# A change to a kernel

A Trainium2 kernel in Tile for eight cores. Each change is traced through the code before it is run; then its result is given, and at the end why.

## The inputs

From the reference program:

~~~python
D_MODEL = 1024
BATCH = 1
SEQ = 1024
DEPTH = 2
N_MIXERS = 4
PLE_DIM = 256
D_FF = 4 * D_MODEL
NORM_EPS = 1e-6
A_HEADS = 8
A_DV = D_MODEL // A_HEADS
A_DQK = A_DV // 2
A_CHUNK = 128
A_SPLITS = (A_HEADS * A_DQK, A_HEADS * A_DQK, D_MODEL, D_MODEL, A_HEADS, A_HEADS)
B_HEADS = 8
B_DK = 128
B_DV = D_MODEL // B_HEADS
B_FDIM = B_HEADS * B_DK
B_CHUNK = 16
B_SPLITS = (B_FDIM, B_FDIM, D_MODEL, D_MODEL)
C_HALF = 2 * D_MODEL
C_GROUPS = 8
C_GROUP_W = C_HALF // C_GROUPS
C_CHUNK = 128
D_RNN = D_MODEL
D_BLOCK_W = 256
D_BLOCKS = D_RNN // D_BLOCK_W
D_CONV = 4
RG_C = 8.0
kernel_name = 'hybrid_mlstm_hgrn2_gmlp_rglru_trunk'
~~~

The reference program's inputs, by name, type and shape, before any split over the cores:

~~~text
x: bfloat16 [1, 1024, 1024]
p: bfloat16 [2, 1, 1024, 256]
norm_gains: bfloat16 [2, 5, 1024]
mlp_w_up: bfloat16 [2, 1024, 4096]
mlp_w_down: bfloat16 [2, 4096, 1024]
ple_w_up: bfloat16 [2, 256, 1024]
ple_w_gate: bfloat16 [2, 1024, 1024]
a_w_in: bfloat16 [1, 1024, 3088]
a_ig_bias: bfloat16 [1, 8]
a_fg_bias: bfloat16 [1, 8]
a_head_gain: bfloat16 [1, 8, 128]
a_w_out: bfloat16 [1, 1024, 1024]
b_w_in: bfloat16 [1, 1024, 4096]
b_lower_bound: bfloat16 [2, 1024]
b_head_gain: bfloat16 [1, 8, 128]
b_w_out: bfloat16 [1, 1024, 1024]
c_w_in: bfloat16 [0, 1024, 4096]
c_ln_gain: bfloat16 [0, 2048]
c_ln_bias: bfloat16 [0, 2048]
c_spatial_w: bfloat16 [0, 8, 128, 128]
c_spatial_b: bfloat16 [0, 8, 128]
c_w_out: bfloat16 [0, 2048, 1024]
d_w_in: bfloat16 [0, 1024, 2048]
d_conv_w: bfloat16 [0, 4, 1024]
d_conv_b: bfloat16 [0, 1024]
d_w_a: bfloat16 [0, 4, 256, 256]
d_b_a: bfloat16 [0, 1024]
d_w_x: bfloat16 [0, 4, 256, 256]
d_b_x: bfloat16 [0, 1024]
d_lambda: bfloat16 [0, 1024]
d_w_out: bfloat16 [0, 1024, 1024]
~~~

## The kernel

This version passes the check below. Parts that the changes do not touch are left out, as marked.

~~~python
import numpy as np
import ml_dtypes
import concourse.bass as bass
import concourse.tile as tile
from concourse import mybir
from concourse.kernels.custom_comms.mesh import tile_mesh_allgather_device
from concourse.libnrt import PhysicalAddress, get_dma_mask_from_physical, logical_to_physical_core_id
AF = mybir.ActivationFunctionType
OP = mybir.AluOpType
AX = mybir.AxisListType
BF = mybir.dt.bfloat16
F32 = mybir.dt.float32
ALL = ("core_a", "core_b", "hbm")
EPS = 1e-6
RG = [list(range(8))]
def input_shard_spec():
    return {
        "x": (None, ALL, None),
        "p": (None, None, ALL, None),
        "mlp_w_up": (None, None, "hbm"),
        "mlp_w_down": (None, "hbm", None),
    }
# ... lines 23 to 54 left out
def kernel(tc, ins, outs):
    nc = tc.nc
    out = outs[0]
    V, S, G, PE = nc.vector, nc.scalar, nc.gpsimd, nc.tensor
    cst = _consts()
    cA = np.concatenate([cst["ident"], cst["maskneg"]], axis=1).astype(ml_dtypes.bfloat16)
    cB = np.concatenate([cst["lm"], cst["lu"], cst["low"]], axis=1).astype(ml_dtypes.bfloat16)
    cadram = nc.inline_tensor(cA, "cst_a")
    cbdram = nc.inline_tensor(cB, "cst_b")
    delta = np.zeros((8, 8, 128), np.float32)
    selhp = np.zeros((8, 4, 128), np.float32)
    for h in range(8):
        delta[h, h] = 1.0
        selhp[h, h // 2, (h % 2) * 64 : (h % 2) * 64 + 64] = 1.0
    f8 = np.concatenate([np.eye(8), np.ones((8, 128))], axis=1).astype(np.float32)
    f8dram = nc.inline_tensor(f8, "cst_f8")
    b8c = np.concatenate([delta.reshape(8, 1024), selhp.reshape(8, 512)], axis=1).astype(ml_dtypes.bfloat16)
    b8dram = nc.inline_tensor(b8c, "cst_b8")
    rkdram = nc.inline_tensor(_rank_table(), "cst_rank")
# ... lines 74 to 76 left out
    with ctx:
        cp = ctx.enter_context(tc.sbuf_pool(name="cp", bufs=1))
# ... lines 79 to 82 left out
        def bank(dtype=F32, name="bk"):
            n = 512 if dtype == F32 else 1024
            return pp.tile([128, n], dtype, name=name, tag="bk")
        def act(shape, dtype, tag, bufs=1):
            return ap_.tile(shape, dtype, name=tag, tag=tag, bufs=bufs)
        def mm(out_, lhsT, rhs, start, stop, skip=False):
            return PE.matmul(out_, lhsT, rhs, start=start, stop=stop, skip_group_check=skip)
        from concourse.mybir import DependencyInfo, DependencyClass, DependencyReason
        S.preload_act_table_set("natural_log_exp_and_others")
        gr = cp.tile([80, 128], BF, name="gr")
        hr = cp.tile([16, 128], BF, name="hr")
        nc.sync.dma_start(out=gr[:], in_=ins["norm_gains"][:, :, :].rearrange("l n (k c) -> (l n k) c", c=128))
        c_a = cp.tile([128, 256], BF, name="c_a")
        nc.sync.dma_start(out=c_a[:], in_=cadram[:, :])
        ident, maskneg = c_a[:, 0:128], c_a[:, 128:256]
        xt = act([128, 1024], BF, "b5")
        nc.sync.dma_start(out=xt[:], in_=ins["x"][0])
        c_b = cp.tile([128, cB.shape[1]], BF, name="c_b")
        lm, lu = c_b[:, 0:1024], c_b[:, 1024:1152]
        low = c_b[:, 1152:1408].rearrange("p (l t) -> p l t", l=4)
        c8 = cp.tile([8, f8.shape[1]], F32, name="c8")
        id8, ones8 = c8[:, 0:8], c8[:, 8:136]
        cb8 = cp.tile([8, b8c.shape[1]], BF, name="cb8")
        delta_t = cb8[:, 0:1024].rearrange("p (h t) -> p h t", h=8)
        selhp_t = cb8[:, 1024:1536].rearrange("p (h t) -> p h t", h=4)
        S.dma_start(out=hr[0:8, :], in_=ins["a_head_gain"][0])
        S.dma_start(out=hr[8:16, :], in_=ins["b_head_gain"][0])
        gb = cp.tile([8, 2], BF, name="gb")
        S.dma_start(out=gb[:, 0:1], in_=ins["a_ig_bias"][0:1, :].rearrange("a h -> h a"))
        S.dma_start(out=gb[:, 1:2], in_=ins["a_fg_bias"][0:1, :].rearrange("a h -> h a"))
        G.dma_start(out=c8[:], in_=f8dram[:, :])
        G.dma_start(out=cb8[:], in_=b8dram[:, :])
        rk = cp.tile([128, 24], F32, name="rk")
        G.dma_start(out=rk[:], in_=rkdram[bass.ds(pid, 1), :, :].rearrange("a p c -> (a p) c"))
# ... lines 117 to 121 left out
        LIM = 3
        def wdma(out_, in_):
            d = nc.sync.dma_start(out=out_, in_=in_)
            if len(wq) >= LIM:
                tc.add_manual_dep(d.ins, wq[-LIM].name, DependencyInfo(DependencyClass.Sync, DependencyReason.DATA), reason="dma window")
            wq.append(d.ins)
        def slab_cols(w, c0, n=512):
            t = wp.tile([128, 4096], BF, name="w", tag="w")
            v = t[:, 0 : 8 * n].rearrange("p (k n) -> p k n", k=8)
            src = w.rearrange("(k p) n -> p k n", p=128)
            for k in range(0, 8, 2):
                wdma(v[:, k : k + 2], src[:, k : k + 2, c0 : c0 + n])
            return v
        def slab_rows(w, r0, nk=4):
            t = wp.tile([128, 4096], BF, name="w", tag="w")
            v = t[:, 0 : nk * 1024].rearrange("p (k n) -> p k n", k=nk)
            src = w[r0 : r0 + nk * 128, :].rearrange("(k p) n -> p k n", p=128)
            for k in range(nk):
                wdma(v[:, k : k + 1], src[:, k : k + 1])
            return v
        ones = cp.tile([128, 128], BF, name="ones")
        V.memset(ones[:], 1.0)
        epsc = cp.tile([128, 2], F32, name="epsc")
        V.memset(epsc[:, 0:1], EPS)
        V.memset(epsc[:, 1:2], EPS * EPS**0.5)
        wz = cp.tile([128, 512], BF, name="wz")
        V.memset(wz[:], 0.0)
        dmy = pd.tile([128, 512], F32, name="dmy", tag="dmy")
        def warm(n, src):
            for _ in range(n):
                PE.matmul(dmy[:, 0 : src.shape[-1]], ones[:], src, start=True, stop=True, skip_group_check=True)
        hT = act([128, 8, 128], F32, "hT")
        warm(9, wz[:])
        gps = bank(BF, "gps")
        PE.transpose(gps[:, 0:80], gr[0:80, :], ident[0:80, 0:80])
        gT = cp.tile([128, 96], F32, name="gT")
        V.tensor_copy(gT[:, 0:80], gps[:, 0:80])
        xps = bank(BF, "xps")
        xv = xps[:].rearrange("p (k t) -> p k t", k=8)
        for k in range(8):
            PE.transpose(xv[:, k], xt[:, k * 128 : (k + 1) * 128], ident)
        PE.transpose(gps[:, 96:112], hr[:], ident[0:16, 0:16])
        V.tensor_copy(gT[:, 80:96], gps[:, 96:112])
        gprod = cp.tile([128, 48], F32, name="gprod")
        NEXT = {(0, 1): (0, 2), (0, 4): (1, 0), (1, 1): (1, 2)}
# ... lines 167 to 171 left out
        def gain(l, n):
            return gT[:, (l * 5 + n) * 8 : (l * 5 + n) * 8 + 8]
        def after(a, b):
            tc.add_manual_dep(a.ins, b.ins.name, DependencyInfo(DependencyClass.NoSync, DependencyReason.DATA), reason="order")
        def bc(ap2, n):
            return ap2.unsqueeze(2).to_broadcast([ap2.shape[0], ap2.shape[1], n])
        def bm(ap2, m):
            return ap2.unsqueeze(1).to_broadcast([ap2.shape[0], m, ap2.shape[1]])
        def sumsq(sq3, nk, out_):
            for k in range(nk):
                mm(out_, ones[:], sq3[:, k], k == 0, k == nk - 1)
        def rsq(out_, in_, scale, bias, tmp):
            if bias is None:
                S.activation(tmp, in_, AF.Ln, scale=scale)
            else:
                S.activation(tmp, in_, AF.Ln, bias=bias, scale=scale)
            S.activation(out_, tmp, AF.Exp, scale=-0.5)
        def hsq(want_rt, src=None):
# ... lines 190 to 194 left out
            if want_rt:
                for k in range(8):
                    mm(ss[:, 128:129], sq[:, k], ones[:, 0:1], k == 0, k == 7)
            return ss
        def rnorm(ss, want_rt=True):
            t1 = act([128, 129], F32, "rbt")
            r = act([128, 129], F32, "rb")
            S.activation(t1[:], ss[:, 0:129], AF.Ln, bias=epsc[:, 0:1], scale=1.0 / 1024)
            S.activation(r[:], t1[:], AF.Exp, scale=-0.5)
            return r[:, 0:128], r[:, 128:129]
        def proj_T(hg, slab, bk, j0=0):
            for half in range(2):
                for m in range(4):
                    for k in range(4 * half, 4 * half + 4):
                        mm(bk[:, m * 128 : (m + 1) * 128], slab[:, k, (j0 + m) * 128 : (j0 + m + 1) * 128], hg[:, k],
                           k == 0 and m == 0, k == 7 and m == 3, skip=True)
        def proj_tok(hg, slab, bk, n=512):
            for k in range(8):
                mm(bk[:, 0:n], hg[:, k], slab[:, k, 0:n], k == 0, k == 7)
        def v4(b):
            return b[:].rearrange("p (m t) -> p m t", m=4)
        def hgold(l, n):
            g = act([128, 8, 128], BF, "hgold")
            nxt = NEXT.get((l, n))
            for a in (0, 4):
                if nxt is None:
                    G.tensor_copy(g[:, a : a + 4], hT[:, a : a + 4])
                else:
                    G.tensor_tensor(g[:, a : a + 4], hT[:, a : a + 4], bc(gain(*nxt)[:, a : a + 4], 128), OP.mult)
            return g
        def finish(l, n, old, yg, ygg, ss, mk_yg=None, q2=None):
            t1 = act([128, 128], F32, "pnt")
            r = act([128, 128], BF, "pnr")
# ... lines 228 to 251 left out
            return hg
        def postnorm(bks, l, n, old, q2=None, fill=None):
            gg = gpo.get((l, n))
            sq = act([128, 8, 128], BF, "sqh")
# ... lines 256 to 267 left out
            def mk_yg(i):
                sl = slice(4 * i, 4 * i + 4)
                return V.tensor_tensor(yg[:, sl], v4(bks[i]), bc(gain(l, n)[:, sl], 128), OP.mult)
            return finish(l, n, old, yg, ygg, ss, mk_yg if gg is not None else None, q2)
        def sigmoid_steps(e, out_):
            V.tensor_scalar(e, e, 1e18, None, OP.min)
            S.activation(e, e, AF.Ln, bias=1.0)
            S.activation(out_, e, AF.Exp, scale=-1.0)
        def w_out_proj(yT, w):
            bks = [bank(name="wo0"), bank(name="wo1")]
            sl = [slab_cols(w, 512 * i) for i in range(2)]
            for half in range(2):
                for i in range(2):
                    for m in range(4):
                        for k in range(half, 8, 2) if w is ins_wo0 else range(4 * half, 4 * half + 4):
                            mm(bks[i][:, m * 128 : (m + 1) * 128], sl[i][:, k, m * 128 : (m + 1) * 128], yT[:, k],
                               half == 0 and m == 0 and k == 0, half == 1 and m == 3 and k == 7, skip=True)
            return bks
        def pair_swap(dst, src):
            with tc.collective(replica_groups=RG, shared_outs=[dst], sems=1, alternate_barrier_sems=True) as tcc:
                for arm in tc.SwitchCoreId([mybir.EngineType.Pool], n=256):
                    me = arm.logical
                    peer = logical_to_physical_core_id(me - me % 8 + (me % 8 ^ 1), arm.node_id_4, trn_type="TRN2")
                    pa = PhysicalAddress.from_phys(peer)
                    tcc.remote_dma(dst, src, remote_sem=tcc.sems[0], pid=pa.pnc, routing_id=pa.rid,
                                   dma_engine_mask=get_dma_mask_from_physical(arm.pa.phys, peer))
                tcc.wait_inc(tcc.sems[0], 16, acquire=[dst])
# ... lines 295 to 315 left out
            def down(o, i, last):
                bk = bank(name="dn")
                for k in range(16):
                    for m in range(4):
                        mm(bk[:, m * 128 : m * 128 + 128], sd[k // 4][:, k % 4, (4 * i + m) * 128 : (4 * i + m + 1) * 128], fT[:, o, k],
                           k == 0 and m == 0, last and k == 15 and m == 3, skip=True)
                return bk
# ... lines 323 to 414 left out
        W = ins["a_w_in"][0]
        ins_wo0 = ins["a_w_out"][0]
        order = tc.manual_schedule(engines={mybir.EngineType.PE, mybir.EngineType.Pool, mybir.EngineType.DVE, mybir.EngineType.Activation})
        order.__enter__()
        hg = act([128, 8, 128], BF, "hg")
# ... lines 420 to 431 left out
        wg = wp.tile([128, 8, 16], BF, name="wg", tag="wg", bufs=1)
        nc.sync.dma_start(out=wg[:], in_=W.rearrange("(k p) n -> p k n", p=128)[:, :, 3072:3088], allow_slow_non_contiguous=True)
        for g in range(2):
            for k in range(8):
                mm(gbk[0:8, g * 128 : (g + 1) * 128], wg[:, k, 8 * g : 8 * g + 8], hg[:, k], k == 0, k == 7)
        for k in range(8):
            mm(ss[:, 128:129], sq[:, k], ones[:, 0:1], k == 0, k == 7)
        rb, rt = rnorm(ss)
        slk = slab_cols(W, 512)
        kbk = bank(name="kbk")
        proj_tok(hg, slk, kbk)
        kTb = bank(name="kTb")
        proj_T(hg, slk, kTb)
        def r8(tag, n=128):
            return act([8, n], F32, "r8" + tag)
        gb32 = cp.tile([8, 2], F32, name="gb32")
        V.tensor_copy(gb32[:], gb[:])
        zg = act([8, 2, 128], F32, "zg")
        V.tensor_tensor(zg[:], gbk[0:8, 0:256].rearrange("p (a t) -> p a t", a=2), bm(rb[0:8, :], 2), OP.mult)
        li, fzb, nab, e8, lf = r8("li"), r8("fz"), r8("na"), r8("e"), r8("lf")
        V.tensor_scalar(fzb[:], zg[:, 1], gb32[:, 1:2], None, OP.add)
        V.scalar_tensor_tensor(nab[:], fzb[:], -1.0, fzb[:], OP.mult, OP.min)
        S.activation(e8[:], nab[:], AF.Exp)
# ... lines 455 to 471 left out
        va = act([128, 8, 132], BF, "va")
        G.memset(va[:, :, 128:129], 1.0)
        slv = [slab_cols(W, 1024 + 512 * i) for i in range(2)]
        vbs = [bank(name="vb0"), bank(name="vb1")]
# ... lines 476 to 484 left out
        aT = act([128, 8], F32, "aT")
# ... lines 486 to 488 left out
        kT = act([128, 4, 128], BF, "b3")
        V.tensor_tensor(kT[:], v4(kTb), bm(rb, 4), OP.mult)
        up = act([128, 4, 129], BF, "b5")
        ubs = [bank(name="ub0"), bank(name="ub1")]
        for i in range(2):
            for q in range(2):
                hp = 2 * i + q
                for s in range(2):
                    h = 2 * hp + s
                    mm(ubs[i][64 * s : 64 * s + 64, q * 129 : q * 129 + 129], kw[:, h], va[:, h, 0:129], True, True)
            (V.tensor_copy if i == 0 else S.copy)(up[:, 2 * i : 2 * i + 2], ubs[i][:, 0:258].rearrange("p (a t) -> p a t", a=2))
        uall = act([128, 8, 516], BF, "agA")
        tile_mesh_allgather_device(tc, uall[:], up[:].rearrange("p a t -> p (a t)"), "R p f -> S p R f", replica_groups=RG)
        slq = slab_cols(W, 0)
        qTb = bank(name="qTb")
        proj_T(hg, slq, qTb)
        ms, cb = act([8, 9], F32, "ms"), act([8, 9], F32, "cb")
        Bj, Aj = spall[:, :, 0], spall[:, :, 1]
        V.memset(ms[:, 0:1], 0.0)
# ... lines 508 to 517 left out
        nM8, wi8, em2 = act([8, 128], BF, "nM8"), act([8, 128], BF, "wi8"), act([8, 128], BF, "em2")
        V.tensor_scalar(nM8[:], A8[:], mst[:], -1.0, OP.max, OP.mult)
        S.activation(wi8[:], nM8[:], AF.Exp, bias=mst[:])
        V.tensor_tensor(t8[:, 8:16], cb[:, 0:8], onehot, OP.mult)
        V.tensor_reduce(cbc[:], t8[:, 8:16], AX.X, OP.add)
        V.tensor_tensor(cbc[:], cbc[:], mst[:], OP.subtract)
        wj = act([8, 8], F32, "wj")
        wjb = act([8, 8], BF, "wjb")
        V.tensor_tensor(wj[:], Ac[:], cb[:, 0:8], OP.subtract)
        V.tensor_tensor(wj[:], wj[:], negj, OP.add)
        S.activation(wjb[:], wj[:], AF.Exp, bias=cbc[:])
        nMd = act([8, 8, 128], BF, "yg")
        V.tensor_tensor(nMd[:], bm(nM8[:], 8), delta_t, OP.mult)
        em8 = r8("em")
        V.tensor_tensor(em8[:], nM8[:], b8[:], OP.subtract)
        V.tensor_scalar(em8[:], em8[:], 20.0, None, OP.min)
        S.activation(em2[:], em8[:], AF.Exp, scale=2.0)
        emd = act([8, 8, 128], BF, "ygg")
        G.tensor_tensor(emd[:], bm(em2[:], 8), delta_t, OP.mult)
        def par(ap3, s):
            return ap3.rearrange("p (a two) t -> p a two t", two=2)[:, :, s]
        wib, wps = bank(name="wib"), bank(name="wps")
        for hp in range(4):
            mm(wib[:, hp * 128 : hp * 128 + 128], selhp_t[:, hp], wi8[:], True, True)
        for hp in range(4):
            mm(wps[:, hp * 8 : hp * 8 + 8], selhp_t[:, hp], wjb[:], True, True)
        qT = act([128, 4, 128], BF, "b4")
        V.scalar_tensor_tensor(qT[:], v4(qTb), 0.125, bm(rb, 4), OP.mult, OP.mult)
        qw = act([128, 4, 128], BF, "b6")
        V.tensor_tensor(qw[:], v4(wib), qT[:], OP.mult)
        wpc = act([128, 4, 8], F32, "wpc")
        V.tensor_copy(wpc[:].rearrange("p a t -> p (a t)"), wps[:, 0:32])
        PT = []
        sbs, xbs = [], []
        for s in range(2):
            sb = bank(name="sb")
            for hp in range(4):
                mm(sb[:, hp * 128 : hp * 128 + 128], kT[64 * s : 64 * s + 64, hp], qT[64 * s : 64 * s + 64, hp], True, True)
            xb = bank(name="xb")
            mm(xb[:], ones[0:8, :], par(nMd[:], s), True, False)
            mm(xb[:], ident, bm(maskneg, 4), False, True)
            ex = act([128, 512], BF, "rl", bufs=2)
            for hp in range(4):
                hc = slice(hp * 128, hp * 128 + 128)
                S.activation(ex[:, hc], xb[:, hc], AF.Exp, bias=aT[:, 2 * hp + s : 2 * hp + s + 1])
            pT_ = act([128, 4, 128], BF, f"b{s+1}")
            PT.append(pT_)
            sbs.append((sb, ex))
        qwj = act([128, 7, 4, 128], BF, "X")
        for j in range(7):
            (V if j < 4 else G).tensor_tensor(qwj[:, j], qw[:], bc(wpc[:, :, j], 128), OP.mult)
            if j in (0, 1):
                sb, ex = sbs[j]
                V.tensor_tensor(PT[j][:].rearrange("p a t -> p (a t)"), sb[:], ex[:], OP.mult)
        og = act([128, 8, 128], BF, "og")
        for i in range(2):
            slo = slab_cols(W, 2048 + 512 * i)
            ob = bank(name="ob")
            proj_T(hg, slo, ob)
            t = act([128, 4, 128], F32, "ogt", bufs=2)
            V.tensor_tensor(t[:], v4(ob), bm(rb, 4), OP.mult)
            sg_ = og[:, 4 * i : 4 * i + 4]
            S.activation(sg_, t[:], AF.Exp, scale=-1.0)
            sigmoid_steps(sg_, sg_)
            G.tensor_tensor(sg_, sg_, bc(gT[:, 80 + 4 * i : 84 + 4 * i], 128), OP.mult)
        ebs, nbs, dbs = [], [], []
        for s in range(2):
            eb = bank(name="eb")
            mm(eb[:], ones[0:8, :], par(emd[:], s), True, True)
            ebs.append(eb)
        for s in range(2):
            nb_, db = bank(name="nb_"), bank(name="db")
            for hp in range(4):
                mm(nb_[:, hp * 128 : hp * 128 + 128], va[:, 2 * hp + s, 0:128], PT[s][:, hp], hp == 0, False, skip=True)
            mm(db[:], ones[:], PT[s][:].rearrange("p a t -> p (a t)"), True, False, skip=True)
            nbs.append(nb_)
            dbs.append(db)
        u4 = uall[:].rearrange("p j (a t) -> p j a t", a=4)
        nj = act([128, 4, 8], F32, "nj")
        V.tensor_tensor(nj[:], u4[:, :, :, 128].rearrange("p j a -> p a j"), wpc[:], OP.mult)
        nst = act([128, 4], F32, "nst")
        V.tensor_reduce(nst[:], nj[:], AX.X, OP.add)
        nb = act([128, 4, 128], BF, "b7")
        V.tensor_copy(nb[:], bc(nst[:], 128))
        hv = [slice(0, 64), slice(64, 128)]
        def inter(s):
            for j in range(7):
                for hp in range(4):
                    mm(nbs[s][:, hp * 128 : hp * 128 + 128], u4[hv[s], j, hp, 0:128], qwj[hv[s], j, hp], False, hp == 3 and j == 6, skip=True)
        Ds = []
        for s in range(2):
            if s == 0:
                inter(0)
            for hp in range(4):
                mm(dbs[s][:, hp * 128 : hp * 128 + 128], nb[hv[s], hp], qw[hv[s], hp], False, hp == 3, skip=True)
            D = act([128, 512], F32, "D", bufs=2)
            Ds.append(D)
        yT = act([128, 8, 128], BF, "yT")
        sqn, ng, t1, rh, mbs = [], [], [], [], [bank(name="mb0"), bank(name="mb1")]
        for s in range(2):
            sqn.append(act([128, 512], BF, "sqn", bufs=2))
            ng.append(act([128, 4, 128], BF, "ng", bufs=2))
            t1.append(act([128, 512], F32, "lnt", bufs=2))
            rh.append(act([128, 4, 128], BF, "rh", bufs=2))
        S.activation(sqn[0][:], nbs[0][:], AF.Square)
        S.activation(Ds[0][:], dbs[0][:], AF.Square)
        V.tensor_tensor(ng[0][:], v4(nbs[0]), par(og[:], 0), OP.mult)
        V.tensor_tensor(Ds[0][:], Ds[0][:], ebs[0][:], OP.max)
        inter(1)
        mm(mbs[0][:], ones[:], sqn[0][:], True, True)
        warm(3, sqn[0][:])
        S.activation(Ds[1][:], dbs[1][:], AF.Square)
        V.scalar_tensor_tensor(Ds[0][:], Ds[0][:], 128 * EPS, mbs[0][:], OP.mult, OP.add)
        V.tensor_tensor(Ds[1][:], Ds[1][:], ebs[1][:], OP.max)
        S.activation(sqn[1][:], nbs[1][:], AF.Square)
        mm(mbs[1][:], ones[:], sqn[1][:], True, True)
        warm(4, sqn[1][:])
        rsq(rh[0][:].rearrange("p a t -> p (a t)"), Ds[0][:], 1.0 / 128, None, t1[0][:])
        V.tensor_tensor(ng[1][:], v4(nbs[1]), par(og[:], 1), OP.mult)
        V.tensor_tensor(par(yT[:], 0), ng[0][:], rh[0][:], OP.mult)
        V.scalar_tensor_tensor(Ds[1][:], Ds[1][:], 128 * EPS, mbs[1][:], OP.mult, OP.add)
        rsq(rh[1][:].rearrange("p a t -> p (a t)"), Ds[1][:], 1.0 / 128, None, t1[1][:])
        V.tensor_tensor(par(yT[:], 1), ng[1][:], rh[1][:], OP.mult)
        bks = w_out_proj(yT, ins_wo0)
        order.__exit__(None, None, None)
        old = hgold(0, 1)
        ld = [nc.sync.dma_start(out=pt[l][:], in_=ins["p"][l, 0]) for l in range(2)]
        ld.append(nc.sync.dma_start(out=c_b[:], in_=cbdram[:, :]))
        for l in range(2):
            ld.append(nc.sync.dma_start(out=blb[l], in_=ins["b_lower_bound"][l : l + 1, :].to_broadcast([128, 1024])))
        for d in ld:
            tc.add_manual_dep(d.ins, wq[-1].name, DependencyInfo(DependencyClass.NoSync, DependencyReason.DATA), reason="late load")
        fin = []
        hg = postnorm(bks, 0, 1, old, fill=lambda: ple_pre(0, fin))
# ... lines 652 to 656 left out
        tc.add_manual_dep(lbi.ins, mlp_mark[0].name, DependencyInfo(DependencyClass.NoSync, DependencyReason.DATA), reason="late")
        S.activation(lb, lb, AF.Exp)
        V.tensor_scalar(lb, lb, 1e18, None, OP.min)
        S.activation(lb, lb, AF.Ln, bias=1.0)
        S.activation(lb, lb, AF.Exp, scale=-1.0)
        S.activation(oml, lb, AF.Identity, scale=-1.0, bias=1.0)
        hg = ple(0, hb, pu0)
        W = ins["b_w_in"][0]
# ... lines 665 to 674 left out
        rb, rt = rnorm(ss)
# ... lines 676 to 682 left out
        va = act([128, 1024], BF, "va")
        es = [act([128, 512], F32, "D", bufs=2) for _ in cs2]
        l1s = [act([128, 512], F32, "lnt", bufs=2) for _ in cs2]
        l2s = [act([128, 512], F32, "ogt", bufs=2) for _ in cs2]
        sgs = [act([128, 512], BF, "rl", bufs=2) for _ in cs2]
        exs = [act([128, 512], BF, "sqn", bufs=2) for _ in cs2]
        eos = [act([128, 512], F32, "eo", bufs=2) for _ in cs2]
        slv = [slab_cols(W, 2048 + 512 * i) for i in range(2)]
        vbs = [bank(name="vb0"), bank(name="vb1")]
        slq = [slab_cols(W, 512 * g) for g in range(2)]
        for i in range(2):
            S.activation(es[i][:], zbs[i][:], AF.Exp, scale=nrt[:])
            V.tensor_scalar(es[i][:], es[i][:], 1e18, None, OP.min)
            G.tensor_tensor(eos[i][:], es[i][:], oml[:, cs2[i]], OP.mult)
        for i in range(2):
# ... lines 698 to 722 left out
        qT = act([128, 8, 128], BF, "b4")
        kT = act([128, 8, 128], BF, "b3")
        Es = []
        def decays(g, units):
            if len(Es) == g:
                Es.append(act([128, 4, 8, 128], BF, f"E{g}" if g else "E"))
            for u in units:
                hh, q = u // 2, u % 2
                h = 4 * g + hh
                eb = bank(name="eb")
                mm(eb[:], lf[:, h * 128 : h * 128 + 128], lm[:, 512 * q : 512 * q + 512], True, True)
                S.activation(Es[g][:, hh, 4 * q : 4 * q + 4].rearrange("p a t -> p (a t)"), eb[:], AF.Exp)
        decays(0, (0, 1))
        up = act([128, 1024], BF, "b5")
        for i, cs in enumerate(cs2):
            ub = bank(name="ub")
            for hh in range(4):
                h = 4 * i + hh
                mm(ub[:, hh * 128 : hh * 128 + 128], kw[:, h * 128 : h * 128 + 128], va[:, h * 128 : h * 128 + 128], True, True)
            (V.tensor_copy if i == 0 else S.copy)(up[:, cs], ub[:])
        uall = act([128, 8, 1024], BF, "agA")
        tile_mesh_allgather_device(tc, uall[:], up[:], "R p f -> S p R f", replica_groups=RG)
# ... lines 745 to 750 left out
        for j in range(6, -1, -1):
            G.tensor_tensor(dl[:, j], dl[:, j + 1], gm[:, j + 1], OP.add)
        G.tensor_tensor(dl[:], dl[:], bc(rk[:, 8:16], 8), OP.add)
        kps = bank(BF, "kps")
        for h in range(8):
            PE.transpose(kps[:, h * 128 : h * 128 + 128], key[:, h * 128 : h * 128 + 128], ident)
        V.tensor_copy(kT[:].rearrange("p h t -> p (h t)"), kps[:])
        decays(0, range(2, 5))
        qbs = [bank(name="qb0"), None]
        proj_T(hg, slq[0], qbs[0])
        V.tensor_tensor(qT[:, 0:4], v4(qbs[0]), bm(rb, 4), OP.mult)
        decays(0, range(5, 8))
        decays(1, range(0, 4))
        qbs[1] = bank(name="qb1")
        proj_T(hg, slq[1], qbs[1])
        decays(1, range(4, 8))
        X = act([128, 7, 8, 128], BF, "X")
        qg = act([128, 8, 128], BF, "b6")
        Adg = act([128, 8, 128], BF, "b2")
        Alo = act([128, 4, 8, 64], BF, "Alo")
        def vw(ap3, side, n):
            return ap3.rearrange("p h (b two n) -> p h b two n", two=2, n=n)[:, :, :, side]
        def half(ap2, n):
            return ap2.rearrange("p (b two n) -> p b two n", two=2, n=n)[:, :, 1]
        def scaled(g):
# ... lines 776 to 782 left out
        def scores(g):
            hs = slice(4 * g, 4 * g + 4)
            todo = []
            ab = bank(name="ab")
            for hh in range(4):
                h = 4 * g + hh
                mm(ab[:, hh * 128 : hh * 128 + 128], kT[:, h], qT[:, h], True, True)
            todo.append((Adg[:, hs], v4(ab), bm(ident, 4)))
            for l in (6, 5, 4, 3, 2, 1, 0):
                n = 1 << l
                if l >= 4:
                    ab = bank(name="ab")
                    a4 = v4(ab)
                    for hh in range(4):
                        mm(ab[:, hh * 128 : hh * 128 + 128], X[:, l, 4 * g + hh], X[:, l, 4 * g + hh], True, True)
                    for b in range(64 // n):
                        s0 = 2 * n * b
                        S.copy(Ahi[s0 : s0 + n, hs, s0 + n : s0 + 2 * n], a4[s0 : s0 + n, :, s0 + n : s0 + 2 * n])
                else:
                    if l % 2:
                        ab = bank(name="ab")
                    a4 = ab[:, 256 * (l % 2) : 256 * (l % 2) + 256].rearrange("p (m t) -> p m t", m=4)
                    for hh in range(4):
                        mm(a4[:, hh].rearrange("p (b n) -> p b n", n=n), X[:, l, 4 * g + hh], half(X[:, l, 4 * g + hh], n), True, True)
                    if l % 2 == 0:
                        todo.append((Alo[:, l : l + 2, hs], ab[:].rearrange("p (l m t) -> p l m t", l=2, m=4),
                                     low[:, l : l + 2].unsqueeze(2).to_broadcast([128, 2, 4, 64])))
            return todo
        def masked(todo):
            for a, b, c in todo:
                V.tensor_tensor(a, b, c, OP.mult)
        og = act([128, 8, 128], BF, "og")
        ts_ = [act([128, 4, 128], F32, "ogt", bufs=2) for _ in range(2)]
        slo = [slab_cols(W, 3072 + 512 * i) for i in range(2)]
        gbs = []
        def gate_head(i):
            gbs.append(bank(name="ob"))
            proj_T(hg, slo[i], gbs[i])
        def gate_scale(i):
            V.tensor_tensor(ts_[i][:], v4(gbs[i]), bm(rb, 4), OP.mult)
        def gate_tail(i, step):
            sg_ = og[:, 4 * i : 4 * i + 4]
            if step == 0:
                S.activation(sg_, ts_[i][:], AF.Exp, scale=-1.0)
            elif step == 1:
                V.tensor_scalar(sg_, sg_, 1e18, None, OP.min)
            else:
                S.activation(sg_, sg_, AF.Ln, bias=1.0)
                S.activation(sg_, sg_, AF.Exp, scale=-1.0)
                G.tensor_tensor(sg_, sg_, ts_[i][:], OP.mult)
        obs = []
        def intra(g):
            ob = bank(name="oh")
            obs.append(ob)
            for hh in range(4):
                h = 4 * g + hh
                o_ = ob[:, hh * 128 : hh * 128 + 128]
                vh = va[:, h * 128 : h * 128 + 128]
                mm(o_, vh, Ahi[:, h], hh == 0, False, skip=True)
                mm(o_, vh, Adg[:, h], False, False, skip=True)
                for l in range(4):
                    n = 1 << l
                    mm(half(o_, n), vh, Alo[:, l, h].rearrange("p (b n) -> p b n", n=n), False, False, skip=True)
        def weigh(e, g, *js):
            for j in js:
                uj = uall[:, j].rearrange("p (h t) -> p h t", h=8)
                if e is S:
                    for h in range(4 * g, 4 * g + 4):
                        S.activation(uj[:, h], uj[:, h], AF.Copy, scale=dj[:, j, h : h + 1])
                else:
                    e.tensor_tensor(uj[:, 4 * g : 4 * g + 4], uj[:, 4 * g : 4 * g + 4], bc(dj[:, j, 4 * g : 4 * g + 4], 128), OP.mult)
        yT = act([128, 8, 128], BF, "yT")
        sqn = [act([128, 512], BF, "sqn", bufs=2) for _ in range(2)]
        ng = [act([128, 4, 128], BF, "ng", bufs=2) for _ in range(2)]
        lt = [act([128, 512], F32, "lnt", bufs=2) for _ in range(2)]
        rh = [act([128, 4, 128], BF, "rh", bufs=2) for _ in range(2)]
        mbs = [None, None]
        def inter(g):
            for j in (0, 4, 5, 1, 2, 6, 3):
                for hh in range(4):
                    h = 4 * g + hh
                    mm(obs[g][:, hh * 128 : hh * 128 + 128], uall[:, j, h * 128 : h * 128 + 128], qg[:, h], False, hh == 3 and j == 3, skip=True)
            S.activation(sqn[g][:], obs[g][:], AF.Square)
        def gated(g):
            for hh in range(4):
                h = 4 * g + hh
                V.scalar_tensor_tensor(ng[g][:, hh], v4(obs[g])[:, hh], gT[:, 88 + h : 89 + h], og[:, h], OP.mult, OP.mult)
        def head_norm(g):
            mbs[g] = bank(name="mb")
            mm(mbs[g][:], ones[:], sqn[g][:], True, True)
            rsq(rh[g][:].rearrange("p a t -> p (a t)"), mbs[g][:], 1.0 / 128, epsc[:, 0:1], lt[g][:])
            V.tensor_tensor(yT[:, 4 * g : 4 * g + 4], ng[g][:], rh[g][:], OP.mult)
        swo = [slab_cols(ins["b_w_out"][0], 512 * i) for i in range(2)]
        bks = []
        def w_out_half(i, hf):
            if hf == 0:
                bks.append(bank(name=f"wo{i}"))
            for m in range(4):
                for k in range(4 * hf, 4 * hf + 4):
                    mm(bks[i][:, m * 128 : (m + 1) * 128], swo[i][:, k, m * 128 : (m + 1) * 128], yT[:, k],
                       m == 0 and k == 0, m == 3 and k == 7, skip=True)
# ... lines 884 to 894 left out
        weigh(V, 0, 1, 2, 3)
        gate_tail(0, 0)
        gate_tail(0, 1)
        td = scores(1)
        gate_tail(0, 2)
        masked(td)
        weigh(G, 1, 0, 5, 1, 2)
        gate_head(1)
        gate_scale(1)
        weigh(S, 1, 4)
        weigh(V, 1, 3, 6)
        inter(0)
        gate_tail(1, 0)
        gate_tail(1, 1)
        gated(0)
        intra(1)
        head_norm(0)
        gate_tail(1, 2)
        inter(1)
        w_out_half(0, 0)
        gated(1)
        head_norm(1)
        w_out_half(1, 0)
        w_out_half(0, 1)
        w_out_half(1, 1)
        order.__exit__(None, None, None)
        old = hgold(1, 1)
        fin = []
        hg = postnorm(bks, 1, 1, old, fill=lambda: ple_pre(1, fin))
        pu1 = fin[0]()
        hb = mlp(1, hg)
        yg, oT, ss = ple(1, hb, pu1)
# ... lines 927 to 965 left out
~~~

## The check

Each version is built for the chip and then run in the instruction-level simulator with its race detector on. The run must end, and the outputs must be finite and agree with the reference within bounds. A version can fail by a data race, a semaphore race, a deadlock, NaN or inf, wrong values, a read of memory that it has not written, or a refusal by the build. The simulator fills memory that was never written with NaN and refuses most reads of bytes that still belong to an earlier tile. Tile gives a tile its slot at its first write; tiles of one tag take their slots in the order in which the code first writes them, while other ready work may be reordered; a deadlock over slots is found when the kernel is built.

## Change 1, to the kernel above

~~~diff
--- before.py
+++ after.py
@@ -65,7 +65,7 @@
     selhp = np.zeros((8, 4, 128), np.float32)
     for h in range(8):
         delta[h, h] = 1.0
-        selhp[h, h // 2, (h % 2) * 64 : (h % 2) * 64 + 64] = 1.0
+        selhp[h, h % 4, (h // 4) * 64 : (h // 4) * 64 + 64] = 1.0
     f8 = np.concatenate([np.eye(8), np.ones((8, 128))], axis=1).astype(np.float32)
     f8dram = nc.inline_tensor(f8, "cst_f8")
     b8c = np.concatenate([delta.reshape(8, 1024), selhp.reshape(8, 512)], axis=1).astype(ml_dtypes.bfloat16)
@@ -88,15 +88,15 @@
         def mm(out_, lhsT, rhs, start, stop, skip=False):
             return PE.matmul(out_, lhsT, rhs, start=start, stop=stop, skip_group_check=skip)
         from concourse.mybir import DependencyInfo, DependencyClass, DependencyReason
+        c_a = cp.tile([128, 256], BF, name="c_a")
+        S.dma_start(out=c_a[:], in_=cadram[:, :])
         S.preload_act_table_set("natural_log_exp_and_others")
+        xt = act([128, 1024], BF, "b5")
+        nc.sync.dma_start(out=xt[:], in_=ins["x"][0])
         gr = cp.tile([80, 128], BF, name="gr")
         hr = cp.tile([16, 128], BF, name="hr")
         nc.sync.dma_start(out=gr[:], in_=ins["norm_gains"][:, :, :].rearrange("l n (k c) -> (l n k) c", c=128))
-        c_a = cp.tile([128, 256], BF, name="c_a")
-        nc.sync.dma_start(out=c_a[:], in_=cadram[:, :])
         ident, maskneg = c_a[:, 0:128], c_a[:, 128:256]
-        xt = act([128, 1024], BF, "b5")
-        nc.sync.dma_start(out=xt[:], in_=ins["x"][0])
         c_b = cp.tile([128, cB.shape[1]], BF, name="c_b")
         lm, lu = c_b[:, 0:1024], c_b[:, 1024:1152]
         low = c_b[:, 1152:1408].rearrange("p (l t) -> p l t", l=4)
@@ -151,7 +151,7 @@
             for _ in range(n):
                 PE.matmul(dmy[:, 0 : src.shape[-1]], ones[:], src, start=True, stop=True, skip_group_check=True)
         hT = act([128, 8, 128], F32, "hT")
-        warm(9, wz[:])
+        warm(7, wz[:])
         gps = bank(BF, "gps")
         PE.transpose(gps[:, 0:80], gr[0:80, :], ident[0:80, 0:80])
         gT = cp.tile([128, 96], F32, name="gT")
@@ -202,11 +202,11 @@
             S.activation(t1[:], ss[:, 0:129], AF.Ln, bias=epsc[:, 0:1], scale=1.0 / 1024)
             S.activation(r[:], t1[:], AF.Exp, scale=-0.5)
             return r[:, 0:128], r[:, 128:129]
-        def proj_T(hg, slab, bk, j0=0):
-            for half in range(2):
+        def proj_T(hg, slab, bk, j0=0, halves=(0, 1)):
+            for half in halves:
                 for m in range(4):
                     for k in range(4 * half, 4 * half + 4):
-                        mm(bk[:, m * 128 : (m + 1) * 128], slab[:, k, (j0 + m) * 128 : (j0 + m + 1) * 128], hg[:, k],
+                        mm(bk[:, m * 128 : (m + 1) * 128], slab[:, k, (j0 + m) * 128 : (j0 + m + 1) * 128] if len(slab.shape) == 3 else slab[:, k, m], hg[:, k],
                            k == 0 and m == 0, k == 7 and m == 3, skip=True)
         def proj_tok(hg, slab, bk, n=512):
             for k in range(8):
@@ -273,16 +273,6 @@
             V.tensor_scalar(e, e, 1e18, None, OP.min)
             S.activation(e, e, AF.Ln, bias=1.0)
             S.activation(out_, e, AF.Exp, scale=-1.0)
-        def w_out_proj(yT, w):
-            bks = [bank(name="wo0"), bank(name="wo1")]
-            sl = [slab_cols(w, 512 * i) for i in range(2)]
-            for half in range(2):
-                for i in range(2):
-                    for m in range(4):
-                        for k in range(half, 8, 2) if w is ins_wo0 else range(4 * half, 4 * half + 4):
-                            mm(bks[i][:, m * 128 : (m + 1) * 128], sl[i][:, k, m * 128 : (m + 1) * 128], yT[:, k],
-                               half == 0 and m == 0 and k == 0, half == 1 and m == 3 and k == 7, skip=True)
-            return bks
         def pair_swap(dst, src):
             with tc.collective(replica_groups=RG, shared_outs=[dst], sems=1, alternate_barrier_sems=True) as tcc:
                 for arm in tc.SwitchCoreId([mybir.EngineType.Pool], n=256):
@@ -437,11 +427,13 @@
         for k in range(8):
             mm(ss[:, 128:129], sq[:, k], ones[:, 0:1], k == 0, k == 7)
         rb, rt = rnorm(ss)
+        def heads2(slab):
+            return slab.rearrange("p k (s m d) -> p k m s d", s=2, m=4)
         slk = slab_cols(W, 512)
         kbk = bank(name="kbk")
         proj_tok(hg, slk, kbk)
         kTb = bank(name="kTb")
-        proj_T(hg, slk, kTb)
+        proj_T(hg, heads2(slk), kTb)
         def r8(tag, n=128):
             return act([8, n], F32, "r8" + tag)
         gb32 = cp.tile([8, 2], F32, name="gb32")
@@ -494,14 +486,14 @@
             for q in range(2):
                 hp = 2 * i + q
                 for s in range(2):
-                    h = 2 * hp + s
+                    h = 4 * s + hp
                     mm(ubs[i][64 * s : 64 * s + 64, q * 129 : q * 129 + 129], kw[:, h], va[:, h, 0:129], True, True)
-            (V.tensor_copy if i == 0 else S.copy)(up[:, 2 * i : 2 * i + 2], ubs[i][:, 0:258].rearrange("p (a t) -> p a t", a=2))
+            S.copy(up[:, 2 * i : 2 * i + 2], ubs[i][:, 0:258].rearrange("p (a t) -> p a t", a=2))
         uall = act([128, 8, 516], BF, "agA")
         tile_mesh_allgather_device(tc, uall[:], up[:].rearrange("p a t -> p (a t)"), "R p f -> S p R f", replica_groups=RG)
         slq = slab_cols(W, 0)
         qTb = bank(name="qTb")
-        proj_T(hg, slq, qTb)
+        proj_T(hg, heads2(slq), qTb)
         ms, cb = act([8, 9], F32, "ms"), act([8, 9], F32, "cb")
         Bj, Aj = spall[:, :, 0], spall[:, :, 1]
         V.memset(ms[:, 0:1], 0.0)
@@ -526,119 +518,143 @@
         V.tensor_tensor(wj[:], Ac[:], cb[:, 0:8], OP.subtract)
         V.tensor_tensor(wj[:], wj[:], negj, OP.add)
         S.activation(wjb[:], wj[:], AF.Exp, bias=cbc[:])
-        nMd = act([8, 8, 128], BF, "yg")
-        V.tensor_tensor(nMd[:], bm(nM8[:], 8), delta_t, OP.mult)
         em8 = r8("em")
         V.tensor_tensor(em8[:], nM8[:], b8[:], OP.subtract)
         V.tensor_scalar(em8[:], em8[:], 20.0, None, OP.min)
         S.activation(em2[:], em8[:], AF.Exp, scale=2.0)
-        emd = act([8, 8, 128], BF, "ygg")
-        G.tensor_tensor(emd[:], bm(em2[:], 8), delta_t, OP.mult)
-        def par(ap3, s):
-            return ap3.rearrange("p (a two) t -> p a two t", two=2)[:, :, s]
         wib, wps = bank(name="wib"), bank(name="wps")
         for hp in range(4):
             mm(wib[:, hp * 128 : hp * 128 + 128], selhp_t[:, hp], wi8[:], True, True)
         for hp in range(4):
             mm(wps[:, hp * 8 : hp * 8 + 8], selhp_t[:, hp], wjb[:], True, True)
+        def rows(bk, g, x8, stop):
+            for hh in range(4):
+                mm(bk[:, hh * 128 : hh * 128 + 128], delta_t[:, 4 * g + hh], x8, hh == 0, stop and hh == 3, skip=True)
         qT = act([128, 4, 128], BF, "b4")
         V.scalar_tensor_tensor(qT[:], v4(qTb), 0.125, bm(rb, 4), OP.mult, OP.mult)
         qw = act([128, 4, 128], BF, "b6")
         V.tensor_tensor(qw[:], v4(wib), qT[:], OP.mult)
         wpc = act([128, 4, 8], F32, "wpc")
         V.tensor_copy(wpc[:].rearrange("p a t -> p (a t)"), wps[:, 0:32])
-        PT = []
-        sbs, xbs = [], []
-        for s in range(2):
+        hv = [slice(0, 64), slice(64, 128)]
+        PT, sbs, exs = [], [], []
+        for g in range(2):
+            xb = bank(name="xb")
+            rows(xb, g, nM8[:], False)
+            mm(xb[:], ident, bm(maskneg, 4), False, True, skip=True)
             sb = bank(name="sb")
-            for hp in range(4):
-                mm(sb[:, hp * 128 : hp * 128 + 128], kT[64 * s : 64 * s + 64, hp], qT[64 * s : 64 * s + 64, hp], True, True)
-            xb = bank(name="xb")
-            mm(xb[:], ones[0:8, :], par(nMd[:], s), True, False)
-            mm(xb[:], ident, bm(maskneg, 4), False, True)
+            for hh in range(4):
+                h = 4 * g + hh
+                mm(sb[:, hh * 128 : hh * 128 + 128], kT[hv[g], hh], qT[hv[g], hh], True, True)
             ex = act([128, 512], BF, "rl", bufs=2)
-            for hp in range(4):
-                hc = slice(hp * 128, hp * 128 + 128)
-                S.activation(ex[:, hc], xb[:, hc], AF.Exp, bias=aT[:, 2 * hp + s : 2 * hp + s + 1])
-            pT_ = act([128, 4, 128], BF, f"b{s+1}")
-            PT.append(pT_)
-            sbs.append((sb, ex))
+            for hh in range(4):
+                hc = slice(hh * 128, hh * 128 + 128)
+                S.activation(ex[:, hc], xb[:, hc], AF.Exp, bias=aT[:, 4 * g + hh : 4 * g + hh + 1])
+            PT.append(act([128, 4, 128], BF, f"b{g + 1}"))
+            sbs.append(sb)
+            exs.append(ex)
         qwj = act([128, 7, 4, 128], BF, "X")
-        for j in range(7):
-            (V if j < 4 else G).tensor_tensor(qwj[:, j], qw[:], bc(wpc[:, :, j], 128), OP.mult)
-            if j in (0, 1):
-                sb, ex = sbs[j]
-                V.tensor_tensor(PT[j][:].rearrange("p a t -> p (a t)"), sb[:], ex[:], OP.mult)
+        for e, j in ((G, 4), (V, 0), (G, 5), (V, 1), (G, 6), (V, 2), (V, 3)):
+            e.tensor_tensor(qwj[:, j], qw[:], bc(wpc[:, :, j], 128), OP.mult)
+            if e is V and j < 2:
+                V.tensor_tensor(PT[j][:].rearrange("p a t -> p (a t)"), sbs[j][:], exs[j][:], OP.mult)
         og = act([128, 8, 128], BF, "og")
-        for i in range(2):
-            slo = slab_cols(W, 2048 + 512 * i)
-            ob = bank(name="ob")
-            proj_T(hg, slo, ob)
-            t = act([128, 4, 128], F32, "ogt", bufs=2)
-            V.tensor_tensor(t[:], v4(ob), bm(rb, 4), OP.mult)
+        slo = [slab_cols(W, 2048 + 512 * i) for i in range(2)]
+        swo = [slab_cols(ins_wo0, 512 * i) for i in range(2)]
+        gbs = [None, None]
+        ts_ = [act([128, 4, 128], F32, "ogt", bufs=2) for _ in range(2)]
+        def gate_scale(i):
+            V.tensor_tensor(ts_[i][:], v4(gbs[i]), bm(rb, 4), OP.mult)
+        def gate_tail(i, step):
             sg_ = og[:, 4 * i : 4 * i + 4]
-            S.activation(sg_, t[:], AF.Exp, scale=-1.0)
-            sigmoid_steps(sg_, sg_)
-            G.tensor_tensor(sg_, sg_, bc(gT[:, 80 + 4 * i : 84 + 4 * i], 128), OP.mult)
-        ebs, nbs, dbs = [], [], []
-        for s in range(2):
-            eb = bank(name="eb")
-            mm(eb[:], ones[0:8, :], par(emd[:], s), True, True)
-            ebs.append(eb)
-        for s in range(2):
-            nb_, db = bank(name="nb_"), bank(name="db")
-            for hp in range(4):
-                mm(nb_[:, hp * 128 : hp * 128 + 128], va[:, 2 * hp + s, 0:128], PT[s][:, hp], hp == 0, False, skip=True)
-            mm(db[:], ones[:], PT[s][:].rearrange("p a t -> p (a t)"), True, False, skip=True)
-            nbs.append(nb_)
-            dbs.append(db)
+            if step == 0:
+                S.activation(sg_, ts_[i][:], AF.Exp, scale=-1.0)
+            elif step == 1:
+                V.tensor_scalar(sg_, sg_, 1e18, None, OP.min)
+            else:
+                S.activation(sg_, sg_, AF.Ln, bias=1.0)
+                S.activation(sg_, sg_, AF.Exp, scale=-1.0)
         u4 = uall[:].rearrange("p j (a t) -> p j a t", a=4)
         nj = act([128, 4, 8], F32, "nj")
+        nst = act([128, 4], F32, "nst")
+        nb = act([128, 4, 128], BF, "b7")
+        Ds = [act([128, 512], F32, "D", bufs=2) for _ in range(2)]
+        yT = act([128, 8, 128], BF, "yT")
+        sqn = [act([128, 512], BF, "sqn", bufs=2) for _ in range(2)]
+        ng = [act([128, 4, 128], BF, "ng", bufs=2) for _ in range(2)]
+        t1 = [act([128, 512], F32, "lnt", bufs=2) for _ in range(2)]
+        rh = [act([128, 4, 128], BF, "rh", bufs=2) for _ in range(2)]
+        nbs, dbs, ebs, mbs = [None] * 2, [None] * 2, [None] * 2, [None] * 2
+        def own(g):
+            nbs[g] = bank(name="nb_")
+            for hh in range(4):
+                mm(nbs[g][:, hh * 128 : hh * 128 + 128], va[:, 4 * g + hh, 0:128], PT[g][:, hh], hh == 0, False, skip=True)
+        def den(g):
+            ebs[g], dbs[g] = bank(name="eb"), bank(name="db")
+            rows(ebs[g], g, em2[:], True)
+            mm(dbs[g][:], ones[:], PT[g][:].rearrange("p a t -> p (a t)"), True, False, skip=True)
+            for hh in range(4):
+                h = 4 * g + hh
+                mm(dbs[g][:, hh * 128 : hh * 128 + 128], nb[hv[g], hh], qw[hv[g], hh], False, hh == 3, skip=True)
+            S.activation(Ds[g][:], dbs[g][:], AF.Square)
+            V.tensor_tensor(Ds[g][:], Ds[g][:], ebs[g][:], OP.max)
+        def inter(g):
+            for j in range(7):
+                for hh in range(4):
+                    mm(nbs[g][:, hh * 128 : hh * 128 + 128], u4[hv[g], j, hh, 0:128], qwj[hv[g], j, hh], False,
+                       hh == 3 and j == 6, skip=True)
+            S.activation(sqn[g][:], nbs[g][:], AF.Square)
+        def gated(g):
+            for hh in range(4):
+                h = 4 * g + hh
+                V.scalar_tensor_tensor(ng[g][:, hh], v4(nbs[g])[:, hh], gT[:, 80 + h : 81 + h], og[:, h], OP.mult, OP.mult)
+        def head_norm(g):
+            mbs[g] = bank(name="mb")
+            mm(mbs[g][:], ones[:], sqn[g][:], True, True)
+            V.scalar_tensor_tensor(Ds[g][:], Ds[g][:], 128 * EPS, mbs[g][:], OP.mult, OP.add)
+            rsq(rh[g][:].rearrange("p a t -> p (a t)"), Ds[g][:], 1.0 / 128, None, t1[g][:])
+        def gate_out(g):
+            V.tensor_tensor(yT[:, 4 * g : 4 * g + 4], ng[g][:], rh[g][:], OP.mult)
+        bks = []
+        def w_out_half(i, hf):
+            if hf == 0:
+                bks.append(bank(name=f"wo{i}"))
+            for m in range(4):
+                for k in range(4 * hf, 4 * hf + 4):
+                    mm(bks[i][:, m * 128 : (m + 1) * 128], swo[i][:, k, m * 128 : (m + 1) * 128], yT[:, k],
+                       m == 0 and k == 0, m == 3 and k == 7, skip=True)
+        gbs[0] = bank(name="ob")
+        proj_T(hg, slo[0], gbs[0])
+        own(0)
         V.tensor_tensor(nj[:], u4[:, :, :, 128].rearrange("p j a -> p a j"), wpc[:], OP.mult)
-        nst = act([128, 4], F32, "nst")
         V.tensor_reduce(nst[:], nj[:], AX.X, OP.add)
-        nb = act([128, 4, 128], BF, "b7")
         V.tensor_copy(nb[:], bc(nst[:], 128))
-        hv = [slice(0, 64), slice(64, 128)]
-        def inter(s):
-            for j in range(7):
-                for hp in range(4):
-                    mm(nbs[s][:, hp * 128 : hp * 128 + 128], u4[hv[s], j, hp, 0:128], qwj[hv[s], j, hp], False, hp == 3 and j == 6, skip=True)
-        Ds = []
-        for s in range(2):
-            if s == 0:
-                inter(0)
-            for hp in range(4):
-                mm(dbs[s][:, hp * 128 : hp * 128 + 128], nb[hv[s], hp], qw[hv[s], hp], False, hp == 3, skip=True)
-            D = act([128, 512], F32, "D", bufs=2)
-            Ds.append(D)
-        yT = act([128, 8, 128], BF, "yT")
-        sqn, ng, t1, rh, mbs = [], [], [], [], [bank(name="mb0"), bank(name="mb1")]
-        for s in range(2):
-            sqn.append(act([128, 512], BF, "sqn", bufs=2))
-            ng.append(act([128, 4, 128], BF, "ng", bufs=2))
-            t1.append(act([128, 512], F32, "lnt", bufs=2))
-            rh.append(act([128, 4, 128], BF, "rh", bufs=2))
-        S.activation(sqn[0][:], nbs[0][:], AF.Square)
-        S.activation(Ds[0][:], dbs[0][:], AF.Square)
-        V.tensor_tensor(ng[0][:], v4(nbs[0]), par(og[:], 0), OP.mult)
-        V.tensor_tensor(Ds[0][:], Ds[0][:], ebs[0][:], OP.max)
+        den(0)
+        gate_scale(0)
+        gate_tail(0, 0)
+        inter(0)
+        gate_tail(0, 1)
+        own(1)
+        gbs[1] = bank(name="ob")
+        gate_tail(0, 2)
+        den(1)
+        proj_T(hg, slo[1], gbs[1], halves=(0,))
         inter(1)
-        mm(mbs[0][:], ones[:], sqn[0][:], True, True)
-        warm(3, sqn[0][:])
-        S.activation(Ds[1][:], dbs[1][:], AF.Square)
-        V.scalar_tensor_tensor(Ds[0][:], Ds[0][:], 128 * EPS, mbs[0][:], OP.mult, OP.add)
-        V.tensor_tensor(Ds[1][:], Ds[1][:], ebs[1][:], OP.max)
-        S.activation(sqn[1][:], nbs[1][:], AF.Square)
-        mm(mbs[1][:], ones[:], sqn[1][:], True, True)
-        warm(4, sqn[1][:])
-        rsq(rh[0][:].rearrange("p a t -> p (a t)"), Ds[0][:], 1.0 / 128, None, t1[0][:])
-        V.tensor_tensor(ng[1][:], v4(nbs[1]), par(og[:], 1), OP.mult)
-        V.tensor_tensor(par(yT[:], 0), ng[0][:], rh[0][:], OP.mult)
-        V.scalar_tensor_tensor(Ds[1][:], Ds[1][:], 128 * EPS, mbs[1][:], OP.mult, OP.add)
-        rsq(rh[1][:].rearrange("p a t -> p (a t)"), Ds[1][:], 1.0 / 128, None, t1[1][:])
-        V.tensor_tensor(par(yT[:], 1), ng[1][:], rh[1][:], OP.mult)
-        bks = w_out_proj(yT, ins_wo0)
+        head_norm(0)
+        gated(0)
+        gate_out(0)
+        proj_T(hg, slo[1], gbs[1], halves=(1,))
+        gate_scale(1)
+        head_norm(1)
+        gate_tail(1, 0)
+        gate_tail(1, 1)
+        gate_tail(1, 2)
+        w_out_half(0, 0)
+        gated(1)
+        gate_out(1)
+        w_out_half(1, 0)
+        w_out_half(0, 1)
+        w_out_half(1, 1)
         order.__exit__(None, None, None)
         old = hgold(0, 1)
         ld = [nc.sync.dma_start(out=pt[l][:], in_=ins["p"][l, 0]) for l in range(2)]
@@ -688,7 +704,7 @@
         exs = [act([128, 512], BF, "sqn", bufs=2) for _ in cs2]
         eos = [act([128, 512], F32, "eo", bufs=2) for _ in cs2]
         slv = [slab_cols(W, 2048 + 512 * i) for i in range(2)]
-        vbs = [bank(name="vb0"), bank(name="vb1")]
+        vbs = [bank(name="vb1"), bank(name="vb0")][::-1]
         slq = [slab_cols(W, 512 * g) for g in range(2)]
         for i in range(2):
             S.activation(es[i][:], zbs[i][:], AF.Exp, scale=nrt[:])
@@ -733,6 +749,8 @@
                 mm(eb[:], lf[:, h * 128 : h * 128 + 128], lm[:, 512 * q : 512 * q + 512], True, True)
                 S.activation(Es[g][:, hh, 4 * q : 4 * q + 4].rearrange("p a t -> p (a t)"), eb[:], AF.Exp)
         decays(0, (0, 1))
+        qbs = [bank(name="qb0"), None]
+        proj_T(hg, slq[0], qbs[0], halves=(0,))
         up = act([128, 1024], BF, "b5")
         for i, cs in enumerate(cs2):
             ub = bank(name="ub")
@@ -755,11 +773,9 @@
         for h in range(8):
             PE.transpose(kps[:, h * 128 : h * 128 + 128], key[:, h * 128 : h * 128 + 128], ident)
         V.tensor_copy(kT[:].rearrange("p h t -> p (h t)"), kps[:])
-        decays(0, range(2, 5))
-        qbs = [bank(name="qb0"), None]
-        proj_T(hg, slq[0], qbs[0])
+        proj_T(hg, slq[0], qbs[0], halves=(1,))
         V.tensor_tensor(qT[:, 0:4], v4(qbs[0]), bm(rb, 4), OP.mult)
-        decays(0, range(5, 8))
+        decays(0, range(2, 8))
         decays(1, range(0, 4))
         qbs[1] = bank(name="qb1")
         proj_T(hg, slq[1], qbs[1])
@@ -826,8 +842,9 @@
                 S.activation(sg_, ts_[i][:], AF.Exp, scale=-1.0)
             elif step == 1:
                 V.tensor_scalar(sg_, sg_, 1e18, None, OP.min)
+            elif step == 2:
+                S.activation(sg_, sg_, AF.Ln, bias=1.0)
             else:
-                S.activation(sg_, sg_, AF.Ln, bias=1.0)
                 S.activation(sg_, sg_, AF.Exp, scale=-1.0)
                 G.tensor_tensor(sg_, sg_, ts_[i][:], OP.mult)
         obs = []
@@ -896,20 +913,22 @@
         gate_tail(0, 0)
         gate_tail(0, 1)
         td = scores(1)
-        gate_tail(0, 2)
         masked(td)
         weigh(G, 1, 0, 5, 1, 2)
+        gate_tail(0, 2)
+        gate_tail(0, 3)
         gate_head(1)
         gate_scale(1)
         weigh(S, 1, 4)
         weigh(V, 1, 3, 6)
+        gate_tail(1, 0)
         inter(0)
-        gate_tail(1, 0)
         gate_tail(1, 1)
+        gate_tail(1, 2)
         gated(0)
         intra(1)
         head_norm(0)
-        gate_tail(1, 2)
+        gate_tail(1, 3)
         inter(1)
         w_out_half(0, 0)
         gated(1)
~~~

### Trace

1. Hunks, in order.
 - `selhp`: head h goes to block `h % 4`, partition half `h // 4`.
 - Preamble: `c_a` moves to the Activation queue, `xt` ahead of `gr` on sync.
 - `warm` goes from 9 to 7.
 - `proj_T`: gains `halves` and a 5-dim slab form.
 - `w_out_proj` removed.
 - `heads2` regroups the `slk` and `slq` columns.
 - `ubs`: h = 4s + hp; both copies now on ScalarE.
 - Mixer A tail: `nMd`, `emd`, `par` removed; `rows`, `own`, `den`, `gated`, `head_norm`, `gate_out`, `w_out_half` added, `inter` rewritten; tag "bk" gets a new write order.
 - Mixer B: `vbs` creation order, `qb0` started early, `decays` merged, `gate_tail` in four steps and moved.

2. Does one head order hold throughout? `selhp[h, h % 4, (h // 4) * 64 : ...]`: h=0 gives block 0, partitions 0-63; h=5 gives block 1, partitions 64-127; h=7 gives block 3, upper half. `ubs` with s=1, hp=1 has h=5 in partitions 64-127, in `up` column 1. `heads2` splits 512 columns as s·256 + m·64 + d, so for m=1 the stationary columns are heads 1 and 5, landing on output partitions 0-63 and 64-127. `kT`, `qT`, `wib`, `wps`, `u4` therefore all hold head 4g+hh at `[hv[g], hh]`. Readers use `aT[:, 4 * g + hh : ...]`, `va[:, 4 * g + hh, 0:128]`, `gT[:, 80 + h : 81 + h]`, `og[:, h]`, and `yT[:, 4 * g : 4 * g + 4]`, in the head order that `w_out` wants. Consistent. The `kw` and `va` fills are partly left out; the printed uses index both by plain head.

3. Is the new stationary operand legal? `slab[:, k, m]` is [128, 2, 64], steps 256 and 1, 128 columns, partitions from dim 0 only. The Trainium skill describes an operand as one start address with step/count pairs in a 4-D layout, which this fits. It gives no rule that the stationary operand must have one free dim. The builder's shape check is unseen: a small residue stays open.

4. `rows` replaces the masked product. `delta_t[:, h]` is [8, 128], nonzero only on partition h, so each matmul gives x8[h, t] on every output partition. The old form gave `ones.T` times (x8 · delta), the same number. K is 8 on both sides, both BF. For `xb`, hh=0 has start and clears the bank's bits; hh=1..3 find their columns clear and overwrite; the mask matmul over 512 columns then adds with start False. For `eb`, the same without the mask. `delta_t` comes from `cb8`, loaded by `G.dma_start(out=cb8[:], ...)` in the preamble. Closed.

5. Accumulation in `nbs` and `dbs`. `own`: start at hh=0, then three disjoint column blocks; `inter` adds 7·4 matmuls, stopping at j=6, hh=3. `dbs`: one full 512-column start, then four adds. No other group shares these banks while they are open. Within each bank a K=128 write precedes K=64 writes, with `hv[1]` in row half 64. Could that be a row-tile collision? The known fault is between different row tiles of one tiling mode; a bank here receives the full array and then just one half, never both halves. The `sb` bank likewise gets only `hv[g]`.

6. Bank slots and cycles in mixer A, the four engines being in written order. First writes: xb0, sb0, xb1, sb1, ob0, nb0, eb0, db0, nb1, eb1, db1, ob1, mb0, mb1, wo0, wo1. `gbs[1] = bank(...)` is called before `den(1)` but takes its slot only at `proj_T(..., halves=(0,))`.
 - xb goes at the exps, sb at `PT[j]`, none needing later PE work.
 - At `den(0)`: ob0, nb0, eb0, db0 live. The Square and max free db0 and eb0; `gate_scale(0)` follows on VectorE and frees ob0.
 - Then nb0, nb1, eb1, db1, ob1: five. Square(1) and max(1) need only `den(1)`.
 - At mb0: nb0, nb1, ob1, mb0. `gated(0)` frees nb0 after the mb0 read.
 - At wo0: nb1 and the new banks; nb1 is freed by `gated(1)`, which needs `gate_tail(1, 2)`, which needs ob1, already complete on PE.
 The pool's count is left out, but five is no more than the old order held: there eb0, eb1, nb0, db0, nb1, db1 were all written before the first release. No growth.

7. Cross-engine order in A. ScalarE: Square db0, tail(0,0), Square nb0, tail(0,2), Square db1, Square nb1, rsq 0, rsq 1, tail(1,0), tail(1,2). VectorE: max 0, gate_scale 0, clamp 0, max 1, stt 0, gated 0, gate_out 0, gate_scale 1, stt 1, clamp 1, gated 1, gate_out 1. PE: den 0, inter 0, own 1, den 1, half of ob1, inter 1, mb0, rest of ob1, mb1, `w_out_half(0, 0)`.
 Does clamp 1 block anything? It needs tail(1,0), which needs gate_scale 1 and follows rsq 1, which needs stt 1, earlier on VectorE. gate_scale 1 needs ob1's second half, which on PE precedes mb1. `w_out_half(0, 0)` reads k=0..3, written by `gate_out(0)`; half 1 reads k=4..7 after `gate_out(1)`. Every edge points forward.

8. Initial values and operand rules. `nb` is written before `den(0)` in code, after `nj` and `nst`. `Ds[g]` is written by the Square before the max. `max(Ds, ebs)`, `stt(Ds, mbs)` and `sbs * exs` take one PSUM input each. Pool's order, j=4, 5, 6, touches SBUF only. `gated` multiplies gain and sigmoid inside one instruction, replacing the Pool multiply; algebra unchanged. The norm formula also keeps `128 * EPS` and scale 1/128.

9. Weight slabs. `slo[0]`, `slo[1]`, `swo[0]`, `swo[1]` are written in the same tag order as before, so the DMA window is the same. `slo[1]` is held until its second half, which waits on no later slab. Redefinition of `inter`, `gated`, `gate_tail` in mixer B happens after all A calls have run, so no late binding bites. `par` and `w_out_proj` have no remaining printed use.

10. Preamble. `ident` is a slice of `c_a`, assigned after the tile exists; the transposes read `c_a`, `gr`, `xt`, each still loaded earlier in code, and Tile adds the waits. `warm(7)` changes only `dmy`.

11. Mixer B start. `qb0` gets half 0 (k=0..3, start at m=0, k=0), then after `ub` and `kps` half 1 with start False until k=7 stop. Does anything clear its bits? Other writes go to other banks while it is live. Its slot is now held across ub0, ub1 and kps: about four banks, with eb, ub and kps released by copies or exps that do not need `qT`. Lines 745-750 are left out. `slq[0]` is issued before this point. `decays(0, range(2, 8))` covers the same units.
 `[bank(name="vb1"), bank(name="vb0")][::-1]` still gives vbs[0]=vb0; slots follow first writes.

12. Mixer B gates. Steps 0, 1, 2, 3 are each called for i=0 and i=1. Order for i=0: step 3 precedes `gated(0)`; for i=1, step 3 precedes `gated(1)`. `gate_tail(1, 0)` on ScalarE before the Square of `inter(0)` needs `gate_scale(1)`, whose `gate_head(1)` precedes `inter(0)` on PE. No cycle; the S copies inside `scores(1)` still run before `gate_tail(0, 2)`.

13. Weighing. No fault found. The riskiest new access is the two-run stationary operand `slab[:, k, m]`; `heads2` makes it 128 columns in the order `selhp` and `ubs` use. What remains is a builder refusal there, or a bank shortage around the early `qb0` in left-out lines. The forecast is that the version passes.

Verdict before the run: it passes the check (chance of passing: 84 in 100).

### Result

The version was refused by the build.

~~~text
AssertionError: matmul: the stationary operand (lhsT) lowers to [[4096, 128], [256, 2], [1, 64]], which must be a [K, M] pattern with exactly one free dimension (got 3 dims including the partition dim); slice or rearrange lhsT so its free dims merge (the compiler back end: "RHS AP can only have one free dimension")
~~~

## Trying a fix

The message refuses a stationary operand lowered to [[4096, 128], [256, 2], [1, 64]]. Here 4096 is the row of the slab tile over 128 partitions, and 256 is the step between the halves `s` that `heads2` makes from 512 columns as s·256 + m·64 + d. Thus `slab[:, k, m]` keeps two free dims, of 2 and 64, which cannot merge because 256 is not 64. The change's 5-dim branch in `proj_T` set this off; both `heads2(slk)` and `heads2(slq)` reach it. Step 3 called the operand fitting and left the builder's check open. To keep this change's head order, a repair must keep heads m and 4+m on the two partition halves, with one free dim per stationary operand. Reordering the slab's load would also reorder `proj_tok(hg, slk, kbk)`, so two 64-column matmuls are issued instead. No other printed stationary operand has two free dims.

~~~diff
--- before.py
+++ after.py
@@ -207,6 +207,11 @@
                 for m in range(4):
                     for k in range(4 * half, 4 * half + 4):
-                        mm(bk[:, m * 128 : (m + 1) * 128], slab[:, k, (j0 + m) * 128 : (j0 + m + 1) * 128] if len(slab.shape) == 3 else slab[:, k, m], hg[:, k],
-                           k == 0 and m == 0, k == 7 and m == 3, skip=True)
+                        if len(slab.shape) == 3:
+                            mm(bk[:, m * 128 : (m + 1) * 128], slab[:, k, (j0 + m) * 128 : (j0 + m + 1) * 128], hg[:, k],
+                               k == 0 and m == 0, k == 7 and m == 3, skip=True)
+                        else:
+                            for s in range(2):
+                                mm(bk[64 * s : 64 * s + 64, m * 128 : (m + 1) * 128], slab[:, k, m, s], hg[:, k],
+                                   k == 0 and m == 0, k == 7 and m == 3, skip=True)
         def proj_tok(hg, slab, bk, n=512):
             for k in range(8):
~~~

Each `slab[:, k, m, s]` is [128, 64] with step 1, and its output lies on partitions 0-63 or 64-127, the form `ubs` already uses. Each half gets its own start at k=0, m=0, which clears only its two quadrants; the later columns overwrite once and then add. Bank and slab counts do not change. The remaining risk is a fault that the refusal hid: a bank shortage around the early `qb0`, or a left-out use of `par`. A pass is expected. Chance of passing: 83 in 100.

The patched version passed the check.

The run confirms that 64-column operands are accepted and that the values and bank order hold in the simulator; the patched version was not run on a chip. The patch cures the fault and keeps the heads m and 4+m paired. It gives up the single 128-column matmul: `kTb` and `qTb` take 64 matmuls each instead of 32. For `slq`, which no printed `proj_tok` reads, a reordered load is another possible place, untested.

## Why change 1 failed

The rule that decides comes from the build's message: a stationary operand needs one run of columns at one step. The general layout of step/count pairs that the Trainium skill gives is wider, so the builder is narrower here and not in conflict with it. Before the change, `slab[:, k, (j0 + m) * 128 : (j0 + m + 1) * 128]` was one unbroken run of neighbouring columns, which put neighbouring heads into each pair.

On a chip. The build refuses this version, so no program exists and nothing reaches a chip.

The trace in hindsight. Step 3 reached the right operand and the right numbers but went wrong in the weighing. It took the general 4-D layout as evidence that a matmul's stationary side accepts it, and left the builder's check as "a small residue". Step 13 named this as the riskiest new access, yet the verdict put the chance of passing at 84 in 100; a named, unclosed suspicion about legality deserved more weight.

The printed code offered a contrast. Its split free dims, such as `half(X[:, l, 4 * g + hh], n)` and `bm(maskneg, 4)`, stand in the moving operand or the output. Printed stationary operands such as `ones[:]`, `ident` and `X[:, l, 4 * g + hh]` are single runs. The `ubs` loop also showed how to fill the partition halves separately, with one matmul for each.

Step 2's head mapping shows that the values would agree, not that the operand is allowed. The patched version keeps that mapping and passes, which fits the mapping being right. Step 13's other worry, a bank shortage around the early `qb0`, did not come about in that run.

To carry over. When a change regroups the columns of a matmul's stationary operand, lower the slice to step/count pairs and check that the free dims merge into one. Several free dims on the moving operand or the output say nothing about lhsT.
